# A change to a kernel

A Trainium2 kernel in raw Bass. Each change is traced through the code before it is run; then its result is given, and at the end why.

## The inputs

From the reference program:

~~~python
D_MODEL = 1024
BATCH = 1
SEQ = 256
DEPTH = 2
N_MIXERS = 4
D_FF = 2816
EPS = 1e-6
S5_GROUP = 16
S5_GROUPS = D_MODEL // S5_GROUP
S5_STATE = 64
DT_MIN = 1e-3
DT_MAX = 1e-1
CONV_W = 31
GM_CHUNK = 128
GM_E = 2 * D_MODEL
GM_HEADS = 8
HEAD_DIM = 64
AT_HEADS = D_MODEL // HEAD_DIM
PATTERNS = ((128, 1), (512, 4), (2048, 16))
N_PATTERNS = len(PATTERNS)
BLOCK = 128
NUM_BUCKETS = 32
MAX_DISTANCE = 2048
N_A_LAYERS = DEPTH // 2
N_B_LAYERS = DEPTH - N_A_LAYERS
ALPHA = (2.0 * DEPTH) ** 0.25
BETA = (8.0 * DEPTH) ** -0.25
LN_EPS = 1e-5
NEG_INF = -1e30
RET_HEADS = 4
RET_QK_DIM = D_MODEL // RET_HEADS
RET_V_DIM = 2 * D_MODEL // RET_HEADS
RET_CHUNK = 128
RET_IN = 2 * RET_HEADS * RET_QK_DIM + 2 * RET_HEADS * RET_V_DIM
NSA_HEADS = 16
NSA_GROUPS = 4
NSA_REP = NSA_HEADS // NSA_GROUPS
NSA_HEAD_DIM = D_MODEL // NSA_HEADS
N_BRANCH = 3
CMP_STRIDE = 16
CMP_LEN = 2 * CMP_STRIDE
CMP_HIDDEN = 256
SLC_BLOCK = 64
SLC_TOPK = 16
WINDOW = 512
Q_BLOCK = 128
PEER_HEADS = 8
def setup_inputs(seed=0):
    out = dict(first_inputs(seed))
    for name, value in second_inputs(seed + 1).items():
        if name != "x":
            out[name + "_2"] = value
    return out
def setup_inputs(seed=0):
    import zlib
    import numpy as np
    out = dict(_drawn_inputs(seed))
    spreads = {}
    factors = {'s5_a_re': 200.0,
     's5_b_glu': 8.0,
     'cv_b_in': 6.198,
     'cv_dw_b': 3.854,
     'cv_ln_b': 6.541,
     'cv_b_out': 4.499,
     'ada_b_2': 3.247,
     'kv_ada_b_2': 29.218,
     'cmp_pe_2': 8.0,
     'cmp_b1_2': 64.0,
     's5_a_im': 15.884,
     's5_log_dt': 15.933,
     's5_b_re': 23.762,
     's5_b_im': 24.406,
     's5_c_re': 23.658,
     's5_c_im': 24.693}
    for name, (base, spread) in spreads.items():
        noise = np.random.default_rng([zlib.crc32(name.encode()), seed]).standard_normal(out[name].shape)
        drawn = base * np.exp(spread * noise) if base else spread * noise
        out[name] = jnp.asarray(drawn.astype(out[name].dtype))
    for name, factor in factors.items():
        out[name] = (out[name] * factor).astype(out[name].dtype)
    return out
~~~

## The kernel

This version passes the check below. Parts that the changes do not touch are left out, as marked.

~~~python
from contextlib import ExitStack, contextmanager, nullcontext
import numpy as np
import concourse.bass as bass
from concourse import mybir
ALU = mybir.AluOpType
ACT = mybir.ActivationFunctionType
AX = mybir.AxisListType
F32 = mybir.dt.float32
F32R = mybir.dt.float32r
U32 = mybir.dt.uint32
I32 = mybir.dt.int32
P = 128
# ... lines 13 to 15 left out
TT = T // P
# ... lines 17 to 42 left out
N_RET, N_PEER0, N_KV, N_NSA, N_PEER1 = range(5)
NORMS = ((1, 0, None), (4, 3, 0), (7, 6, 1), (9, 8, 1), (12, 11, 2))
# ... lines 45 to 68 left out
class Ring:
    def __init__(self, k, total):
        self.k, self.total = k, total
        self.landed = [k.nc.alloc_semaphore(f"landed{j}") for j in range(RING)]
        self.hi_done = k.nc.alloc_semaphore("hi_done")
        self.lo_done = k.nc.alloc_semaphore("lo_done")
        self.used = k.nc.alloc_semaphore("used")
        self.early = k.nc.alloc_semaphore("early")
        self.issued = self.next = self.n_early = self.split_to = 0
    def take(self, n):
        first = self.next
# ... lines 80 to 87 left out
    def wait_used(self, eng, n, more=0):
# ... lines 89 to 139 left out
def stage(k, names, on=False):
    nc = k.nc
    k.stages += 1
    sems = {n: nc.alloc_semaphore(f"{n}_{k.stages}") for n in names.split()}
    k.opened += list(sems.values())
    if k.block is None:
        k.blocks = ExitStack()
        k.block = k.blocks.enter_context(nc.Block(no_gpsimd_drain=True))
    yield sems, k.block
    if on:
        return
    @k.block.gpsimd
    def _(pool):
        pool.drain()
    k.blocks.close()
    k.block, sems, k.opened = None, k.opened, []
    numbers = sorted(x.num for x in sems)
    begin = 0
    for at in range(1, len(numbers) + 1):
        if at == len(numbers) or numbers[at] != numbers[at - 1] + 1:
            nc.gpsimd.sem_clear(range(numbers[begin], numbers[at - 1] + 1))
            begin = at
    for x in k.cleared:
        nc.release_semaphore(x)
    k.cleared = sems
class Steps:
    def __init__(self, eng, sem):
        self.eng, self.sem, self.n = eng, sem, 0
# ... lines 168 to 185 left out
        first = full * unroll
    else:
        first = unroll
# ... lines 189 to 191 left out
    at = COLS[name]
# ... lines 193 to 238 left out
    return k.hT[:, lo, :, :].rearrange("p c t -> p (c t)")[:, 0:n * m].rearrange("p (c t) -> p c t", c=n)
def products(pe, out, a, b, start, stop):
    for x, y in ((0, 0), (0, 1), (1, 0)):
# ... lines 242 to 247 stand in the diff
        k, gate, ln_g, ln_b, out = self.k, self.gate, self.ln_g, self.ln_b, self.out
        leaving = Leaving(k, s, last)
        rows = out.rearrange("(a p) n -> p a n", p=P)
# ... lines 251 to 255 left out
        def _(sp):
            sp.dma_start(k.row[:, 0, :], k.dram["rows"][ROWS[ln_g]]).then_inc(s["g_in"], 16)
            sp.dma_start(k.row[:, 1, :], k.dram["rows"][ROWS[ln_b]]).then_inc(s["b_in"], 16)
            for n, (tt, cols) in enumerate(pieces):
                sp.wait_ge(s["l_normed"], n + 1)
                sp.dma_start(rows[:, tt, cols], k.x[:, tt, cols]).then_inc(s["out_done"], 16)
            sp.wait_ge(s["out_done"], 16 * len(pieces))
        @block.scalar
        def _(act):
            for tt in range(TT):
                act.wait_ge(s["l_moments"], tt + 1)
                act.activation(root(tt), aggr(tt)[:, 1:2], ACT.Sqrt, bias=k.eps[:, 2:3]).then_inc(s["l_rooted"], 1)
        @block.vector
        def _(v):
            st = Steps(v, s["l_dve"])
# ... lines 271 to 284 left out
            def centre(tt):
                if tt == 0:
                    v.wait_ge(s["g_in"], 16)
                st.done(v.scalar_tensor_tensor(k.tmp[:, tt, :], k.x[:, tt, :], aggr(tt)[:, 0:1], k.row[:, 0, :],
                                               ALU.subtract, ALU.mult))
                v.wait_ge(s["l_rooted"], tt + 1)
                st.link(v.reciprocal(inverse(tt), root(tt)))
            def finish(tt, cols):
                v.scalar_tensor_tensor(k.x[:, tt, cols], k.tmp[:, tt, cols], inverse(tt), k.row[:, 1, cols],
                                       ALU.mult, ALU.add).then_inc(s["l_normed"], 1)
# ... lines 295 to 298 left out
            v.wait_ge(s["b_in"], 16)
# ... lines 300 to 303 left out
            finish(*pieces[1])
            finish(*pieces[2])
def row_at(k, n):
# ... lines 307 to 314 stand in the diff
    def ready(self, eng, tt, half):
        if tt == 0:
            eng.wait_ge(self.s["rows_in"], half + 1)
# ... lines 318 to 324 left out
class PostNorm:
    def __init__(self, k, s, leaving, coef, biased=False):
        self.k, self.s, self.leaving, self.coef, self.biased = k, s, leaving, coef, biased
    def at(self, n):
        return self.k.stat[:, n:n + 1]
    def half(self, ap, h):
        return ap[:, h * HALF:(h + 1) * HALF]
    def y(self, tt, h):
        return self.half(self.k.tmp[:, tt, :], h) if self.biased else self.k.ps[:, 2 * tt + h, :]
    def yg(self, tt):
        return self.k.big[:, 2048 + 1024 * tt:3072 + 1024 * tt]
    def squares(self, act, tt):
# ... lines 337 to 346 left out
        act.activation(self.at(4 + tt), self.at(2 * tt + 1), ACT.Sqrt, scale=1.0 / self.coef ** 2,
                       bias=self.at(6 + tt)).then_inc(s["l_rooted"], 1)
    def gains(self, v, tt):
        k, s = self.k, self.s
        if self.biased:
            for h in range(2):
                self.leaving.ready(v, tt, h)
                v.tensor_tensor(self.y(tt, h), k.ps[:, 2 * tt + h, :], self.half(row_at(k, 1), h), ALU.add).then_inc(s["l_biased"], 1)
            v.wait_ge(s["l_biased"], 2 * tt + 2)
        for h in range(2):
            v.wait_ge(s["l_squared"], 2 * tt + h + 1)
            if h == 0:
                v.tensor_scalar(self.at(6 + tt), self.at(2 * tt), 1.0 / self.coef ** 2, EPS / self.coef ** 2,
                                ALU.mult, ALU.add).then_inc(s["l_bias"], 1)
            v.tensor_tensor(self.half(self.yg(tt), h), self.y(tt, h), self.half(row_at(k, 0), h), ALU.mult).then_inc(s["l_gained"], 1)
    def update(self, v, st, tt, halves):
        k, s = self.k, self.s
        v.wait_ge(s["l_gained"], 2 * tt + 2)
        v.wait_ge(s["l_rooted"], tt + 1)
        st.link(v.reciprocal(self.at(8 + tt), self.at(4 + tt)))
        for cols in halves:
            v.scalar_tensor_tensor(k.x[:, tt, cols], self.yg(tt)[:, cols], self.at(8 + tt), k.x[:, tt, cols], ALU.mult,
# ... lines 369 to 377 stand in the diff
        return self.k.ps[:, self.bank[kc], (kc % 2) * T:(kc % 2) * T + T]
# ... lines 379 to 384 stand in the diff
        @block.scalar
        def _(act):
            norm.squares(act, 0)
            norm.squares(act, 1)
            act.wait_ge(s["l_updated"], 1)
            act.activation(k.ps[:, 4:6, :].rearrange("p b n -> p (b n)"), k.x[:, 0, :], ACT.Square, scale=1.0 / 32,
                           accum_out=at(10)).then_inc(s["l_xsquared"], 1)
            act.wait_ge(s["l_xsquared"], 1)
            act.activation(at(14), at(10), ACT.Sqrt, bias=k.eps[:, 0:1]).then_inc(s["l_xrooted"], 1)
            for h in range(2):
                act.wait_ge(s["l_updated"], 2 + h)
                act.activation(k.ps[:, 4 + h, :], norm.half(k.x[:, 1, :], h), ACT.Square, scale=1.0 / 32,
                               accum_out=at(11 + h)).then_inc(s["l_xsquared"], 1)
            act.wait_ge(s["l_xsquared"], 3)
            act.wait_ge(s["l_xbias"], 1)
            act.activation(at(15), at(12), ACT.Sqrt, bias=at(13)).then_inc(s["l_xrooted"], 1)
        @block.vector
        def _(v):
            st = Steps(v, s["l_dve"])
            v.wait_ge(k.w.early, k.w.n_early)
            norm.gains(v, 0)
            norm.update(v, st, 0, WHOLE)
            norm.gains(v, 1)
# ... lines 408 to 414 stand in the diff
        def _(pe):
            leaving.warm(pe, LEAVE_WARM)
    def enter_left(self, s, block, first, done):
        k, pre = self.k, self.pre
        root, inv = k.stat[:, 15:16], k.stat[:, 17:18]
        @block.scalar
        def _(act):
            for kc in range(KC):
                act.wait_ge(s["e_turned"], self.banks(kc))
                act.activation(k.hT[:, 0, kc, :], self.turned(kc), ACT.Copy, scale=col(k, "norm_pre", pre * KC + kc)).then_inc(s["e_hi"], 1)
# ... lines 425 to 430 stand in the diff
            for kc in range(KC):
                v.wait_ge(s["e_hi"], self.of_bank(kc))
                v.scalar_tensor_tensor(k.hT[:, 1, kc, :], self.turned(kc), col(k, "norm_pre", pre * KC + kc),
# ... lines 434 to 439 stand in the diff
                pe.wait_ge(s["e_normed"], 1 + kc // (KC // 2))
                last = pe.transpose(self.turned(kc)[:, P:T], k.tmp[:, 1, kc * P:(kc + 1) * P], k.ident[:, :])
                if self.of_bank(kc) == kc + 1:
                    last.then_inc(s["e_turned"], 1)
# ... lines 444 to 447 left out
    def enter(self, s, block, first, done):
        if self.left:
            self.enter_left(s, block, first, done)
            return
        k, post, pre = self.k, self.post, self.pre
        mean_y, mean_x, root_y, root_x, inv_y, inv_x = (lambda tt, at=at: k.stat[:, at + tt:at + tt + 1]
                                                        for at in (0, 2, 4, 6, 8, 10))
        y = lambda tt: k.tmp[:, tt, :] if self.bias else k.ps[:, 2 * tt:2 * tt + 2, :].rearrange("p b n -> p (b n)")
# ... lines 456 to 488 left out
            st = Steps(v, s["e_dve"])
# ... lines 490 to 493 left out
                v.tensor_tensor(half(yg(tt), h), src, half(row_at(k, 0), h), ALU.mult).then_inc(s["e_gained"], 1)
# ... lines 495 to 519 left out
                v.tensor_scalar(k.tmp[:, tt, :], k.x[:, tt, :], inv_x(tt), None, ALU.mult).then_inc(s["e_normed"], 1)
# ... lines 521 to 533 left out
class FirstEntry(Entry):
    def __init__(self, k, pre, landed):
        super().__init__(k, pre)
        self.splits_first, self.landed = True, landed
    def enter(self, s, block, first, done):
        k, pre = self.k, self.pre
# ... lines 540 to 557 left out
            st = Steps(v, s["e_dve"])
# ... lines 559 to 561 left out
                v.tensor_scalar(k.tmp[:, tt, :], k.x[:, tt, :], inv(tt), None, ALU.mult).then_inc(s["e_normed"], 1)
# ... lines 563 to 568 left out
        def _(pool):
            at = ScanLayout(k)
            pool.wait_ge(s["e_lo"], KC)
# ... lines 572 to 576 left out
        def _(pe):
            pe.wait_ge(self.landed["ident_in"], 16)
            for tt in range(TT):
                pe.wait_ge(s["e_normed"], tt + 1)
                for kc in range(KC):
                    last = pe.transpose(self.turned(kc)[:, tt * P:(tt + 1) * P], k.tmp[:, tt, kc * P:(kc + 1) * P], k.ident[:, :])
                    if tt == TT - 1 and self.of_bank(kc) == kc + 1:
                        last.then_inc(s["e_turned"], 1)
def ln_row(k, n):
    return k.big[:, 28672 + 1024 * n:29696 + 1024 * n]
def ln_loads(k, gate, which=None):
    loads = [(ln_row(k, 0), bc(k.mod_rows[gate:gate + 1, :], [P, D]))]
    if which:
# ... lines 590 to 602 stand in the diff
        root, inv, off = (lambda tt, at=at: k.stat[:, at + tt:at + tt + 1] for at in (4, 8, 10))
        aggr = lambda tt: k.stat[:, 12 + 2 * tt:14 + 2 * tt]
        stats = lambda tt: k.stat[:, 16 + 12 * tt:28 + 12 * tt]
        @block.scalar
        def _(act):
            if not self.ln:
                norm.squares(act, 0)
                norm.squares(act, 1)
                return
            for tt in range(TT):
                act.wait_ge(s["l_moments"], tt + 1)
                act.activation(root(tt), aggr(tt)[:, 1:2], ACT.Sqrt, bias=k.eps[:, 2:3]).then_inc(s["l_rooted"], 1)
                if tt == 0:
                    act.wait_ge(s["l_inverse"], 1)
                    act.activation(k.x[:, 0, :], k.x[:, 0, :], ACT.Identity, scale=inv(0), bias=off(0)).then_inc(s["l_normed"], 1)
        @block.vector
        def _(v):
            st = Steps(v, s["l_dve"])
# ... lines 621 to 628 left out
            def gated(tt):
# ... lines 630 to 645 left out
            v.scalar_tensor_tensor(off(0), aggr(0)[:, 0:1], -1.0, inv(0), ALU.mult, ALU.mult).then_inc(s["l_inverse"], 1)
# ... lines 647 to 655 left out
        at = kc // 2 % 2 * T
# ... lines 657 to 659 left out
    def enter(self, s, block, first, done):
        k, ln = self.k, self.ln
# ... lines 662 to 669 left out
        def _(act):
            for tt in range(0 if self.left else TT):
# ... lines 672 to 677 left out
                else:
# ... lines 679 to 682 left out
                    act.activation(root(tt), mean_y(tt), ACT.Sqrt, scale=1.0 / self.coef ** 2,
                                   bias=k.eps[:, 1:2]).then_inc(s["e_rooted"], 1)
            for n in range(done, 2):
                k.w.split_hi(act, first + n)
            def even(kc):
                act.wait_ge(s["e_turned"], kc // 4 + 1)
                act.activation(self.value(kc), self.turned(kc), ACT.Identity, scale=k.gain[:, self.norm, 0, kc:kc + 1],
                               bias=k.gain[:, self.norm, 1, kc:kc + 1]).then_inc(s["e_value"], 1)
            def high(kc):
                if kc % 2:
                    act.wait_ge(s["e_odd"], kc // 2 + 1)
                else:
                    act.wait_ge(s["e_value"], kc // 2 + 1)
                act.activation(k.hT[:, 0, kc, :], self.value(kc), ACT.Copy).then_inc(s["e_hi"], 1)
# ... lines 697 to 702 left out
                    even(kc + 4)
        @block.vector
        def _(v):
# ... lines 706 to 711 stand in the diff
                                        ALU.mult).then_inc(s["e_normed"], 1)
            elif ln:
                def gated(tt):
                    for h in range(2):
                        st.done(v.tensor_tensor(half(k.tmp[:, tt, :], h), k.ps[:, 2 * tt + h, :], half(ln_row(k, 0), h), ALU.mult))
                def moments(tt):
                    st.wait()
                    st.link(v.scalar_tensor_tensor(k.x[:, tt, :], k.x[:, tt, :], ALPHA, k.tmp[:, tt, :], ALU.mult, ALU.add))
# ... lines 720 to 722 left out
                    v.bn_aggr(aggr(tt), stats(tt)).then_inc(s["e_squared"], 1)
                gated(0)
                moments(0)
                gated(1)
                v.wait_ge(s["e_rooted"], 1)
                v.wait_ge(s["e_squared"], 1)
                st.link(v.reciprocal(inv(0), root(0)))
                v.scalar_tensor_tensor(off(0), aggr(0)[:, 0:1], -1.0, inv(0), ALU.mult, ALU.mult).then_inc(s["e_inverse"], 1)
# ... lines 731 to 734 left out
                v.tensor_scalar(k.x[:, 1, :], k.x[:, 1, :], aggr(1)[:, 0:1], inv(1), ALU.subtract, ALU.mult).then_inc(s["e_normed"], 1)
            else:
                def gain(tt, h):
                    v.tensor_tensor(half(yg(tt), h), k.ps[:, 2 * tt + h, :], half(row_at(k, 0), h), ALU.mult).then_inc(s["e_gained"], 1)
# ... lines 739 to 743 left out
                v.wait_ge(s["e_gained"], 4)
                for tt in range(TT):
                    v.wait_ge(s["e_rooted"], tt + 1)
                    st.link(v.reciprocal(inv(tt), root(tt)))
                    v.scalar_tensor_tensor(k.x[:, tt, :], yg(tt), inv(tt), k.x[:, tt, :], ALU.mult,
                                           ALU.add).then_inc(s["e_updated"], 1)
            for kc in range(KC):
                if kc % 2 == 0:
                    v.wait_ge(s["e_turned"], kc // 4 + 1)
                    v.tensor_scalar(self.value(kc + 1), self.turned(kc + 1), k.gain[:, self.norm, 0, kc + 1:kc + 2],
                                    k.gain[:, self.norm, 1, kc + 1:kc + 2], ALU.mult, ALU.add).then_inc(s["e_odd"], 1)
                v.wait_ge(s["e_hi"], kc + 1)
                v.tensor_tensor(k.hT[:, 1, kc, :], self.value(kc), k.hT[:, 0, kc, :].bitcast(F32), ALU.subtract).then_inc(s["e_lo"], 1)
        @block.tensor
        def _(pe):
            if not self.left:
# ... lines 760 to 766 stand in the diff
                        pe.wait_ge(s["e_squared"], 2)
                else:
                    pe.wait_ge(s["e_updated"], tt + 1)
                    pe.wait_ge(s["e_rooted"], 2)
                for kc in range(KC):
                    if self.left and ln:
                        pe.wait_ge(s["e_normed"], 1 + kc // (KC // 2))
                    last = pe.transpose(self.turned(kc)[:, tt * P:(tt + 1) * P], k.x[:, tt, kc * P:(kc + 1) * P], k.ident[:, :])
                    if tt == TT - 1 and kc % 4 == 3:
                        last.then_inc(s["e_turned"], 1)
    def rows(self, v, s, f):
        k = self.k
        if self.ln and 2 <= f < 2 + 2 * TT:
            n, tt = (f - 2) // TT, (f - 2) % TT
            if n:
                v.wait_ge(s["e_rows"], tt + 1)
            v.tensor_tensor(k.x[:, tt, :], k.x[:, tt, :], ln_row(k, 1 + n), ALU.add if n else ALU.mult).then_inc(s["e_rows"], 1)
    def more_columns(self, act, s, kc):
        k, (norm, columns) = self.k, self.more
        act.activation(columns[:, kc, :], self.turned(kc), ACT.Identity, scale=k.gain[:, norm, 0, kc:kc + 1],
# ... lines 787 to 793 stand in the diff
        self.k, self.src, self.other, self.more, self.cleared = k, src, other, None, cleared
    def enter(self, s, block, first, done):
        k, src, other = self.k, self.src, self.other
# ... lines 797 to 824 left out
                v.tensor_tensor(k.hT[:, 1, kc, :], src[:, kc, :], k.hT[:, 0, kc, :].bitcast(F32), ALU.subtract).then_inc(s["e_lo"], 1)
GIVEN = 2
class GivenEntry(SplitEntry):
    given, lo_first = GIVEN, 2
# ... lines 829 to 840 left out
                v.tensor_tensor(k.hT[:, 1, kc, :], src[:, kc, :], k.hT[:, 0, kc, :].bitcast(F32), ALU.subtract).then_inc(s["e_lo"], 1)
# ... lines 842 to 845 left out
def splitting(k, block, first, n, after=None, act_first=None, entry=None, ahead=0, beside=None, leave=None, root=True):
    done = k.w.split_before(first)
# ... lines 848 to 862 left out
        if ahead and root:
            load_root_table(k, act)
    @block.vector
# ... lines 866 to 871 stand in the diff
            for f in range(n):
                if f + AHEAD < n + ahead:
                    k.w.split_lo(v, first + f + AHEAD)
                beside(v, f)
        else:
            rounds(v, n + ahead - AHEAD, RING, tile)
        if beside:
            for f in range(n, n + 3):
                beside(v, f)
# ... lines 881 to 940 left out
        for tt in range(TT):
# ... lines 942 to 944 left out
    for tt in range(TT):
        for at, (n, lhsT, gated) in enumerate(tiles):
# ... lines 947 to 958 left out
    def part(at, tt, half, used=False):
# ... lines 960 to 976 left out
def project_columns(k, n, evacuate, early=(), entry=None, ahead=0, finish=None, root=True):
    first = k.w.take(n)
    with stage(k, "stored " + (entry.sems if entry else "")) as (s, block):
# ... lines 980 to 985 left out
        def _(pe):
            def tile(f, j, i):
                if not known(f) or f >= 4:
                    pe.wait_ge(s["stored"], f - 3)
# ... lines 990 to 994 left out
                column_product(k, pe, first + j, k.ps[:, 4 + j % 4, 0:T], i,
                               s["e_lo"] if entry and known(f) and f == 0 else None)
            rounds(pe, n, RING, tile)
        def after(act, f):
            k.w.wait_used(act, first + f)
            evacuate(act, f, k.ps[:, 4 + f % 4, 0:T]).then_inc(s["stored"], 1)
            if entry and entry.more and f >= n - KC // 2:
                for kc in range(2 * (f - n) + KC, 2 * (f - n) + KC + 2):
                    entry.more_columns(act, s, kc)
        def finished(v, f):
            if f >= 3:
                v.wait_ge(s["stored"], f - 2)
# ... lines 1007 to 1018 stand in the diff
        def _(sp):
            k.w.stream(sp, (), late)
        @block.tensor
        def _(pe):
            for f in range(n - 2 if leave else n):
                g, kc = f // KC, f % KC
                if g >= 2 and kc == 0:
                    pe.wait_ge(s["stored"], 4 * (g - 1))
                if entry and f >= entry.given:
                    pe.wait_ge(s["e_lo"], f + 1 - entry.given)
# ... lines 1029 to 1031 left out
            if leave:
                last_row_products(k, pe, [(first + f, lambda lo, tt, f=f: part(f, lo)[:, tt * P:(tt + 1) * P],
                                           (s["e_lo"], f + 1 - entry.given)) for f in (n - 2, n - 1)],
                                  lambda tt, half: k.ps[:, 2 * tt + half, :], s)
            if behind:
# ... lines 1037 to 1046 left out
        splitting(k, block, first, n, after if evacuate else None, ahead=ahead, entry=entry,
                  beside=beside and (lambda v, f: beside(v, s["beside"], f)), leave=leave, root=not behind)
# ... lines 1049 to 1052 left out
class ModAccumulation:
    sems = "mod_bias mod_used mod_landed0 mod_landed1 mod_landed2 mod_landed3"
    def __init__(self, k, first_row, rows, at):
        self.k, self.row, self.rows, self.n = k, first_row, rows, KC * rows
        self.acc = [k.big[:, at + D * r:at + D * r + D] for r in range(rows)]
        self.issued = self.summed = 0
    def tile(self, m):
        at = MOD_AT + D * (m % MOD_BUFS)
# ... lines 1061 to 1098 left out
MOD_SEMS = "m_summed m_out m_turned m_columns m_stored m_gain"
class ModSums:
    def __init__(self, k, parts, kept, bank, norms, s):
        self.k, self.kept, self.bank, self.norms, self.s = k, kept, bank, norms, s
        self.rows = [(p.row + r, p.acc[r]) for p in parts for r in range(p.rows)]
        self.gates = [(n, row) for n, (row, acc) in enumerate(self.rows) if row in GATES]
        self.first = self.rows[0][0]
# ... lines 1106 to 1145 left out
    def stored(self, sp):
        sp.wait_ge(self.s["m_stored"], 16 * len(self.gates))
    def gpsimd(self, pool):
# ... lines 1149 to 1151 left out
        for n in self.norms:
            scale, shift, ln = NORMS[n]
# ... lines 1154 to 1164 left out
class HeldUps:
    def __init__(self, k, n, func, dst, bank, s):
        self.k, self.n, self.func, self.dst, self.bank, self.s = k, n, func, dst, bank, s
        self.first = k.w.take(n)
# ... lines 1169 to 1187 left out
def held_downs(k, items, src, s, block, lo_in_order, summed, ready, gelus, weights):
    first = k.w.take(items)
# ... lines 1190 to 1218 left out
    def _(pool):
        def item(f, j):
# ... lines 1221 to 1224 left out
            pool.tensor_tensor(k.gatedT[:, j % 2, 0, :], a, bc(k.iota[:, 0:1], [P, T]), ALU.subtract).then_inc(s["held_hi"], 1)
            pool.wait_ge(s["held_hi"], f + 1)
            pool.tensor_tensor(k.gatedT[:, j % 2, 1, :], a, k.gatedT[:, j % 2, 0, :].bitcast(F32),
                               ALU.subtract).then_inc(s["held"], 1)
        for f in range(items):
            item(f, f % 2)
def gated_mlp(k, items, ups, func, factor, early=(), start=True, beside=None, entry=None, ahead=0, late=(), paired=True, within=None, ready=None, leave=None):
    per = ups + 1
    deep = 4 // ups if paired else 4
# ... lines 1234 to 1238 left out
    first = k.w.take(n_tiles)
    steady = first + 2 * ups
    BODY = 4
# ... lines 1242 to 1249 stand in the diff
                done = 1
        @block.sync
        def _(sp):
            if beside:
                beside.loads(sp, s)
# ... lines 1255 to 1258 left out
        def _(pe):
            def up(f, j, n, i):
                if not known(f) or f >= deep:
                    pe.wait_ge(s["up_sum" if paired else "multiplied"], f - deep + 1)
                if entry and paired and ups == 2 and known(f) and f == 0:
                    entering_products(k, pe, n, lambda t: bank(0, t)[:, 0:T], lambda t: bank(0, t)[:, T:2 * T], s)
                    return
                for u in range(ups):
                    columns = s["e_lo"] if entry and known(f) and f == 0 and u == 0 else None
# ... lines 1268 to 1387 left out
                v.tensor_tensor(k.acted[:, j % 2, :], k.acted[:, j % 2, :], factor(f, j), ALU.mult).then_inc(s["multiplied"], 1)
# ... lines 1389 to 1415 left out
def ffn(k, i, j, entry, leave, early=(), beside=None, ahead=AHEAD, paired=True):
# ... lines 1417 to 1423 left out
class ScanLayout:
    def __init__(self, k):
        big = k.big
        of_tiles = lambda at: big[:, at:at + 4096].rearrange("p (s m) -> p s m", s=ST)
        self.into = [of_tiles(2048 + 4096 * n) for n in range(2)]
        self.turned = [of_tiles(10240 + 4096 * n) for n in range(2)]
        self.outof = [of_tiles(18432 + 4096 * n) for n in range(2)]
        self.cos, self.sin = (big[:, 26624 + 2048 * n:28672 + 2048 * n].rearrange("p (s q) -> p s q", s=ST) for n in range(2))
        self.cx = [big[:, 30720 + 1024 * n:31744 + 1024 * n].rearrange("p (s h) -> p s h", s=ST) for n in range(2)]
        self.inner = self.turned[0]
        self.u = big[:, 0:2048].rearrange("p (c t) -> p c t", c=KC)
        self.y = big[:, 14336:16384].rearrange("p (c t) -> p c t", c=KC)
        self.chunks = k.tmp[:, :, :].rearrange("p a n -> p (a n)").rearrange("p (s q) -> p s q", s=ST)
        self.mag4 = k.gain[:, :, :, :].rearrange("p a b c -> p (a b c)")[:, 0:ST]
        picks = k.pickT[:, :, :].rearrange("p a n -> p (a n)")
        acted = k.acted[:, :, :].rearrange("p b t -> p (b t)")
        self.skip = [acted, picks[:, 0:512]]
        self.mult = picks[:, 512:768]
        self.work = [big[:, 2048 + 512 * g:2560 + 512 * g] for g in range(8)]
        self.z = [big[:, 6144 + 512 * g:6656 + 512 * g] for g in range(8)]
class ScanTables:
    sems = "bc_in dt_exp mag_exp red sines zeroed table summed placed"
    def __init__(self, k, landed):
        big = k.big
        self.k, self.par, self.at, self.landed = k, s5_par(k), ScanLayout(k), landed
        self.bc_in = [big[:, 4096 + 512 * n:4608 + 512 * n].rearrange("p (s h) -> p s h", s=ST) for n in range(4)]
        self.terms = [big[:, 6144 + 1024 * n:7168 + 1024 * n].rearrange("p (n s h) -> p n s h", n=2, s=ST) for n in range(2)]
        self.pairs = [big[:, 4096 + 1024 * n:5120 + 1024 * n].rearrange("p (n s h) -> p n s h", n=2, s=ST) for n in range(2)]
        self.sums = [[big[:, 8192 + 1024 * b + 512 * n:8704 + 1024 * b + 512 * n].rearrange("p (s h) -> p s h", s=ST) for n in range(2)]
                     for b in range(2)]
        self.prod = big[:, 6144:7168].rearrange("p (s q) -> p s q", s=ST)
        blocks_of = lambda dst, slot: [(dst, slot + GH * h, h) for h in range(2)]
        self.places = ([blocks_of(self.at.turned, 32 * (STEP - 1 - n)) for n in range(STEP)] +
                       [blocks_of(self.at.outof, 32 * n) for n in range(STEP)])
        self.pieces = None
# ... lines 1459 to 1462 left out
        for m, at, begin, end in ((0, 0, 16, 28), (1, 0, 28, 32), (1, 1, 0, 8), (2, 1, 8, 20), (3, 1, 20, 32)):
# ... lines 1464 to 1498 left out
        for dst, at, h in self.places[b]:
# ... lines 1500 to 1511 left out
        k, par, at = self.k, self.par, self.at
        st = Steps(v, s["table"])
        q = lambda n: par[:, n, :]
        tt = lambda o, a, b, op: st.link(v.tensor_tensor(q(o), q(a), q(b), op))
# ... lines 1516 to 1634 left out
    at = ScanLayout(k)
    into, turned, outof, inner, chunks = at.into, at.turned, at.outof, at.inner, at.chunks
    cols_of = lambda name, n: k.cols[:, COLS[name]:COLS[name] + n]
    first = k.w.take(KC)
# ... lines 1639 to 1679 left out
        splitting(k, block, first, KC, after, entry=entry, ahead=AHEAD)
        to = chunks.rearrange("p (c j) q -> p c j q", j=4)
# ... lines 1682 to 1847 left out
    first = k.w.take(KC)
# ... lines 1849 to 1877 left out
                v.tensor_tensor(yT[:, f, :], yT[:, f, :], uT[:, f, :], ALU.mult).then_inc(s["gated"], 1)
# ... lines 1879 to 1893 left out
def conv(k, mods, entry, leave):
# ... lines 1895 to 1912 left out
    n_tiles = 2 * KC
    first = k.w.take(n_tiles)
# ... lines 1915 to 1921 stand in the diff
        @block.sync
        def _(sp):
            def gated(sp):
                sp.wait_ge(s["gated_v"], len(CONV_VECTOR))
                sp.wait_ge(s["gated_p"], len(CONV_GPSIMD + CONV_TENSOR))
            k.w.stream(sp, (), row_loads(k, "post11", "cv_b_out"), gated)
            mod.stored(sp)
        @block.tensor
        def _(pe):
            slots = mod.slots()
            for f in range(n_tiles):
                if f >= 4:
                    pe.wait_ge(s["stored"], f - 3)
# ... lines 1935 to 1941 left out
            pe.wait_ge(s["stored"], n_tiles)
# ... lines 1943 to 1971 left out
        def _(act):
            def store(f):
                c, gate = f // 2, f % 2
                k.w.wait_used(act, first + f)
                act.activation((g if gate else a)[:, c, :], k.ps[:, 4 + f % 4, 0:T], ACT.Sigmoid if gate else ACT.Identity,
                               bias=col(k, "cv_b_in", c + KC * gate)).then_inc(s["stored"], 1)
# ... lines 1978 to 2011 left out
            left, turn = True, 0
            while left:
                left = False
                for more in (ahead, work):
                    for _ in more:
                        left = True
# ... lines 2018 to 2032 left out
            def silu(c):
                act.wait_ge(s["normed"], c + 1)
                act.activation(sq[:, c, :], z[:, c, :], ACT.Silu, scale=col(k, "cv_ln_g", c),
                               bias=col(k, "cv_ln_b", c)).then_inc(s["silued"], 1)
# ... lines 2037 to 2059 left out
        def _(v):
# ... lines 2061 to 2092 left out
            def norm(c):
# ... lines 2094 to 2106 left out
        def _(pool):
# ... lines 2108 to 2111 left out
            def gated(c):
# ... lines 2113 to 2168 left out
class RetentionScores:
    sems = " scored decayed"
    def __init__(self, k, qk, dec, prob, heads, evacuated=0):
        self.k, self.qk, self.dec, self.prob, self.heads, self.evacuated = k, qk, dec, prob, heads, evacuated
# ... lines 2173 to 2194 left out
def retention_core(k, mods, qk, val, gate, dec, prob, leave):
# ... lines 2196 to 2199 left out
    first = k.w.take(n_tiles)
# ... lines 2201 to 2205 left out
    inverse = lambda h: k.stat[:, 24 + 2 * (h % 2):26 + 2 * (h % 2)]
    bank = lambda h, tt: 4 + 2 * (h % 2) + tt
    columns = lambda h, tt: out[:, tt, 512 * h:512 * h + 512]
# ... lines 2209 to 2215 stand in the diff
        def _(sp):
            k.w.stream(sp, (), ln_loads(k, 2, "00"))
            mod.stored(sp)
# ... lines 2219 to 2340 left out
            moments(3)
            columns_lo(2)
            columns_lo(3)
# ... lines 2344 to 2350 stand in the diff
    keys = big[:, 4096:6144].rearrange("p (c n) -> p c n", c=16)
    sc_ = big[:, 6144:10240].rearrange("p (t c n) -> p t c n", t=TT, c=16)
    comb = big[:, 10240:10240 + TT * PH * N_PAIRS].rearrange("p (r n) -> p r n", n=N_PAIRS)
# ... lines 2354 to 2369 left out
    one1 = k.tmp[:, 0, :].rearrange("p (g q i) -> p g q i", g=2, q=4)
    one2 = k.tmp[:, 1, :].rearrange("p (g q i) -> p g q i", g=2, q=4)
    func = ACT.Gelu_apprx_tanh
# ... lines 2373 to 2379 stand in the diff
        def _(sp):
            k.w.stream(sp)
        @block.gpsimd
        def _(pool):
            beside.lo_parts(pool, AHEAD, HELD + AHEAD)
        @block.tensor
        def _(pe):
            for tt in range(TT):
                for g in range(4):
                    if tt:
                        pe.wait_ge(s["stored"], g + 1)
# ... lines 2391 to 2394 left out
            beside.tensor(pe)
# ... lines 2396 to 2622 left out
def other_columns(k):
    return k.big[:, 18432:20480].rearrange("p (c t) -> p c t", c=KC)
def shared_kv(k, entry):
# ... lines 2626 to 2641 left out
    project_columns(k, 8, keep, entry=entry, ahead=AHEAD, root=False)
    first = k.w.take(4)
    with stage(k, "blocked") as (s, block):
# ... lines 2645 to 2665 left out
        def beside(v, f):
            for m in range(6 * f - 6, 6 * f) if 1 <= f <= 2 else range(12, 16) if f == 3 else ():
                blocked(v, 1, m)
        splitting(k, block, first, 4, after, ahead=AHEAD, beside=beside, root=False)
# ... lines 2670 to 2673 left out
    first = k.w.take(8)
# ... lines 2675 to 2677 left out
    with stage(k, "blocks_hi blocks_lo w2_in rows turned gelued spread zeroed multiplied") as (s, block):
# ... lines 2679 to 2713 left out
        def _(act):
# ... lines 2715 to 2724 left out
            for c in range(2):
                act.wait_ge(s["turned"], c + 1)
                for h in range(2):
                    act.activation(hid[:, c, h, :], k.ps[:, 2 + c, h * NB:(h + 1) * NB], ACT.Gelu_apprx_tanh,
                                   bias=col(k, "cmp_b1", 2 * c + h)).then_inc(s["gelued"], 1)
# ... lines 2730 to 2756 left out
def nsa(k, leave):
# ... lines 2758 to 2801 left out
    with stage(k, names) as (s, block):
# ... lines 2803 to 3006 left out
        def _(act):
            def expose(i):
# ... lines 3009 to 3013 left out
                for b in range(2):
                    act.activation(pr[:, m, b * nk:(b + 1) * nk], score_bank(i)[:, b * nk:(b + 1) * nk], ACT.Exp,
                                   bias=small[:, m, 2 + b:3 + b], accum_out=small[:, m, 4 + b:5 + b]).then_inc(s["exped"], 1)
# ... lines 3017 to 3061 left out
def build(nc, dram, out, total):
    with ExitStack() as ctx:
# ... lines 3064 to 3067 left out
        k.cleared, k.opened, k.block = [], [], None
# ... lines 3069 to 3072 left out
        k.tmp = sb("tmp", [P, TT, D])
# ... lines 3074 to 3096 left out
        with stage(k, "x0_in x1_in cols_in ident_in iota_in par_in eps_in cleared", on=True) as (landed, block):
# ... lines 3098 to 3118 left out
            def _(sp):
                for tt in range(TT):
                    sp.dma_start(k.x[:, tt, :], k.dram["x_in"][tt * P:(tt + 1) * P]).then_inc(s[f"x{tt}_in"], 16)
                sp.dma_start(k.ident[:, :], k.dram["ident_in"]).then_inc(s["ident_in"], 16)
                sp.dma_start(k.cols[:, :], k.dram["cols_in"]).then_inc(s["cols_in"], 16)
# ... lines 3124 to 3133 stand in the diff
            lambda: ffn(k, 1, 0, to_ffn10, to_conv, beside=mods[1]), lambda: conv(k, mods[:2], to_conv, to_ffn11),
            lambda: ffn(k, 1, 1, to_ffn11, to_ret, beside=mods[2]), lambda: retention(k, mods[2:], to_ret, to_peer0),
            lambda: peer(k, 0, to_peer0, ln_loads(k, 5, "01"), AHEAD, to_kv),
            lambda: (shared_kv(k, to_kv), nsa(k, to_peer1)),
            lambda: peer(k, 1, to_peer1, ln_loads(k, 13), 0, LastNorm(k, ln_row(k, 0), "ln_g11", "ln_b11", out)),
# ... lines 3139 to 3255 left out
~~~

## The check

Each version is built for the chip and then run in the instruction-level simulator with its race detector on. The run must end, and the outputs must be finite and agree with the reference within bounds. A version can fail by a data race, a semaphore race, a deadlock, NaN or inf, wrong values, a read of memory that it has not written, or a refusal by the build. The simulator fills memory that was never written with NaN and refuses most reads of bytes that still belong to an earlier tile. The race detector takes semaphore waits and drains, with what follows from them, as order. Queue order serves between TensorE's matmuls and transposes, except in the row-tile case below; on another engine it does not order a compute instruction's write after an earlier compute instruction's read, whatever the distance. It also counts as data races, when nothing orders them, two engines on one PSUM bank and 32-partition quadrant, reads included; two matmuls from different row tiles of one tiling mode into one bank and quadrant; and two Pool instructions in which different Q7 cores both read or both write the same 16 partitions, the cores being counted from each operand's start partition. A wait on an engine's compute instruction covers its earlier compute instructions. Most reads of SBUF or PSUM bytes last written under another tensor's name are refused, padding included.

## Change 1, to the kernel above

~~~diff
--- before.py
+++ after.py
@@ -242,6 +242,8 @@
         last = pe.matmul(out, a(x), b(y), start=start and x + y == 0, stop=stop and x == 1)
     return last
 class LastNorm:
+    joined = False
+    leave_sems = " rows_in l_dve l_rooted l_moments l_normed g_in b_in out_done"
     def __init__(self, k, gate, ln_g, ln_b, out):
         self.k, self.gate, self.ln_g, self.ln_b, self.out = k, gate, ln_g, ln_b, out
     def leave(self, s, block, last):
@@ -307,8 +309,8 @@
     return k.big[:, 1024 * n:1024 * n + 1024]
 def row_loads(k, *names):
     return [(row_at(k, n), k.dram["rows"][ROWS[name]]) for n, name in enumerate(names)]
-LEAVE_SEMS = (" rows_in l_biased l_squared l_bias l_gained l_rooted l_updated l_xsquared l_xbias l_xrooted l_normed"
-              " l_moments l_inverse l_dve g_in b_in out_done")
+LEAVE_POST = " rows_in l_dve l_squared l_bias l_gained l_rooted l_updated"
+LEAVE_LN = " rows_in l_dve l_rooted l_moments l_inverse l_normed"
 class Leaving:
     def __init__(self, k, s, last):
         self.k, self.s, self.last = k, s, last
@@ -369,9 +371,15 @@
                                    ALU.add).then_inc(s["l_updated"], 1)
 WHOLE, IN_HALVES = (slice(0, D),), (slice(0, HALF), slice(HALF, D))
 class Entry:
-    sems = "e_biased e_gained e_squared e_rooted e_updated e_normed e_turned e_hi e_lo e_dve"
-    def __init__(self, k, pre, post=False, coef=1.0, bias=False):
+    @property
+    def sems(self):
+        return "e_normed e_turned e_hi e_lo e_dve" + ("" if self.left else " e_biased e_gained e_squared e_rooted e_updated")
+    @property
+    def leave_sems(self):
+        return LEAVE_POST + " l_xsquared l_xbias l_xrooted l_normed" + (" l_biased" if self.bias else "")
+    def __init__(self, k, pre, post=False, coef=1.0, bias=False, joined=False):
         self.k, self.pre, self.post, self.coef, self.bias, self.more = k, pre, post, coef, bias, None
+        self.joined = joined
         self.left = self.splits_first = False
     bank = (0, 1, 2, 2, 3, 3, 7, 7)
     def turned(self, kc):
@@ -379,6 +387,7 @@
     def leave(self, s, block, last):
         k = self.k
         self.left = True
+        self.of_leave = s
         leaving = Leaving(k, s, last)
         norm = PostNorm(k, s, leaving, self.coef, self.bias)
         at = norm.at
@@ -408,7 +417,7 @@
             norm.update(v, st, 1, IN_HALVES)
             v.wait_ge(s["l_xrooted"], 1)
             st.link(v.reciprocal(at(16), at(14)))
-            v.tensor_scalar(k.tmp[:, 0, :], k.x[:, 0, :], at(16), None, ALU.mult)
+            v.tensor_scalar(k.tmp[:, 0, :], k.x[:, 0, :], at(16), None, ALU.mult).then_inc(s["l_normed"], 1)
             v.wait_ge(s["l_xsquared"], 2)
             v.tensor_scalar(at(13), at(11), 1.0, EPS, ALU.mult, ALU.add).then_inc(s["l_xbias"], 1)
         @block.tensor
@@ -425,6 +434,8 @@
         @block.vector
         def _(v):
             st = Steps(v, s["e_dve"])
+            if self.joined:
+                v.wait_ge(self.of_leave["l_xrooted"], 2)
             st.link(v.reciprocal(inv, root))
             for cols in IN_HALVES:
                 v.tensor_scalar(k.tmp[:, 1, cols], k.x[:, 1, cols], inv, None, ALU.mult).then_inc(s["e_normed"], 1)
@@ -434,6 +445,8 @@
                                        k.hT[:, 0, kc, :].bitcast(F32), ALU.mult, ALU.subtract).then_inc(s["e_lo"], 1)
         @block.tensor
         def _(pe):
+            if self.joined:
+                pe.wait_ge(self.of_leave["l_normed"], 1)
             for kc in range(KC):
                 pe.transpose(self.turned(kc)[:, 0:P], k.tmp[:, 0, kc * P:(kc + 1) * P], k.ident[:, :])
             for kc in range(KC):
@@ -590,13 +603,20 @@
         loads += [(ln_row(k, 1), k.dram["rows"][ROWS["ln_g" + which]]), (ln_row(k, 2), k.dram["rows"][ROWS["ln_b" + which]])]
     return loads
 class ModEntry:
-    sems = "e_gained e_squared e_rooted e_updated e_inverse e_normed e_turned e_value e_odd e_hi e_lo e_dve e_rows"
-    def __init__(self, k, norm, ln=True, coef=1.0, more=None):
-        self.k, self.norm, self.ln, self.coef, self.more = k, norm, ln, coef, more
+    @property
+    def sems(self):
+        return ("e_normed e_turned e_value e_odd e_hi e_lo e_dve e_rows" +
+                ("" if self.left else " e_gained e_squared e_rooted e_updated e_inverse"))
+    @property
+    def leave_sems(self):
+        return LEAVE_LN if self.ln else LEAVE_POST
+    def __init__(self, k, norm, ln=True, coef=1.0, more=None, joined=False):
+        self.k, self.norm, self.ln, self.coef, self.more, self.joined = k, norm, ln, coef, more, joined
         self.left = False
     def leave(self, s, block, last, stored=None):
         k = self.k
         self.left = True
+        self.of_leave = s
         leaving = Leaving(k, s, last)
         norm = PostNorm(k, s, leaving, self.coef)
         half = norm.half
@@ -706,6 +726,9 @@
             st = Steps(v, s["e_dve"])
             if self.left:
                 if ln:
+                    if self.joined:
+                        v.wait_ge(self.of_leave["l_rooted"], 2)
+                        v.wait_ge(self.of_leave["l_moments"], 2)
                     st.link(v.reciprocal(inv(1), root(1)))
                     for cols in IN_HALVES:
                         v.tensor_scalar(k.x[:, 1, cols], k.x[:, 1, cols], aggr(1)[:, 0:1], inv(1), ALU.subtract,
@@ -760,7 +783,9 @@
                 warm(k, pe, first, WARM_LN if ln else WARM)
             for tt in range(1 if ln and self.left else 0, TT):
                 if self.left:
-                    pass
+                    if self.joined and not ln:
+                        pe.wait_ge(self.of_leave["l_gained"], 2 * TT)
+                        pe.wait_ge(self.of_leave["l_updated"], tt + 1)
                 elif ln:
                     pe.wait_ge(s["e_normed"], tt + 1)
                     if tt:
@@ -787,7 +812,7 @@
                        bias=k.gain[:, norm, 1, kc:kc + 1])
 class SplitEntry:
     sems = "e_sum e_func e_hi e_lo"
-    given, lo_first = 0, 1
+    given, lo_first, joined = 0, 1, False
     def part(self, kc, lo):
         return self.k.hT[:, lo, kc, :]
     def __init__(self, k, src, other=None, cleared=()):
@@ -866,6 +891,8 @@
     def _(v):
         def tile(f, j, i):
             k.w.split_lo(v, first + AHEAD + j, i)
+        if joins(entry):
+            v.wait_ge(k.w.lo_done, 2 * (first + done))
         for m in range(done, AHEAD):
             k.w.split_lo(v, first + m)
         if beside:
@@ -1007,12 +1034,14 @@
                 finish(v, f - 3)
         beside = finished if finish else (lambda v, f: entry.rows(v, s, f)) if isinstance(entry, ModEntry) else None
         splitting(k, block, first, n, after, entry=entry, ahead=ahead, beside=beside, root=root)
+def joins(norm):
+    return bool(norm) and norm.joined
 def project_rows(k, groups=1, evacuate=None, start=True, stop=True, ahead=0, late=(), entry=None, beside=None, leave=None, behind=None):
     n = KC * groups
     first = k.w.take(n)
     part = entry.part if entry else lambda kc, lo: k.hT[:, lo, kc, :]
-    names = "stored beside " + (entry.sems if entry else "") + (LEAVE_SEMS if leave else "") + (behind.sems if behind else "")
-    with stage(k, names) as (s, block):
+    names = "stored beside " + (entry.sems if entry else "") + (leave.leave_sems if leave else "") + (behind.sems if behind else "")
+    with stage(k, names, joins(leave)) as (s, block):
         if entry:
             entry.enter(s, block, first, k.w.split_before(first))
         @block.sync
@@ -1242,8 +1271,8 @@
     done = k.w.split_before(first)
     done_hi = max(done, 2) if entry else done
     k.w.split_to = first + n_tiles + ahead
-    names = ["activated multiplied gated_hi gated" + (" low_out up_sum" if paired else "") + (LEAVE_SEMS + " last_hi last_lo" if leave else "")] + [x.sems for x in (beside, entry) if x]
-    with (nullcontext(within) if within else stage(k, " ".join(names))) as (s, block):
+    names = ["activated multiplied gated_hi gated" + (" low_out up_sum" if paired else "") + (leave.leave_sems + " last_hi last_lo" if leave else "")] + [x.sems for x in (beside, entry) if x]
+    with (nullcontext(within) if within else stage(k, " ".join(names), joins(leave))) as (s, block):
         if entry:
             entry.enter(s, block, first, done)
             if isinstance(entry, FirstEntry):
@@ -1915,7 +1944,7 @@
     down = k.w.take(KC)
     names = ("stored zero_v zero_p gated_v gated_p tap_v product tap_p diagonal tap_t chunk_v chunk_p chunk_t mean_in centred squared_ var_in rooted"
              " inverse normed silued hi lo ")
-    with stage(k, names + Entry.sems + " " + MOD_SEMS + LEAVE_SEMS) as (s, block):
+    with stage(k, names + entry.sems + " " + MOD_SEMS + leave.leave_sems, joins(leave)) as (s, block):
         entry.enter(s, block, first, k.w.split_before(first))
         mod = ModSums(k, mods, big[:, 26624:27648], 2, (N_RET, N_PEER0, N_KV, N_NSA), s)
         k.w.split_to = down + KC + AHEAD
@@ -2209,7 +2238,7 @@
     def turned(kc):
         return k.ps[:, bank(kc // 4, kc % 4 // 2), kc % 2 * T:kc % 2 * T + T]
     names = "scored decayed summed moments rooted inverted centred scaled turned hi lo dve " + MOD_SEMS
-    with stage(k, names + LEAVE_SEMS) as (s, block):
+    with stage(k, names + leave.leave_sems, joins(leave)) as (s, block):
         mod = ModSums(k, mods, k.tmp[:, 0, :], 0, (N_PEER1,), s)
         scores = RetentionScores(k, qk, dec, prob, range(2, RH))
         @block.sync
@@ -2344,7 +2373,7 @@
         leave.leave(s, block, first + n_tiles - 1, mod.stored)
 PEER_SEMS = ("scored stored dve maxed exped picked turned picks_in " + HELD_SEMS +
              " placed first second_v second_p second_a far scattered act_stored weighted extra_done extra_gelu extra_weighted"
-             " held_hi held activated multiplied gated_hi gated low_out up_sum last_hi last_lo" + LEAVE_SEMS)
+             " held_hi held activated multiplied gated_hi gated low_out up_sum last_hi last_lo")
 def peer(k, layer, entry, late, ahead, leave):
     big = k.big
     qT = big[:, 0:4096].rearrange("p (c t) -> p c t", c=16)
@@ -2373,7 +2402,7 @@
     project_columns(k, 16, lambda act, f, ps: act.activation(qT[:, f, :], ps, ACT.Copy),
                     [(keys, k.dram["peer_keys"][layer])], entry=entry, ahead=AHEAD, root=False)
     iota = k.ps[:, 7, 0:P]
-    with stage(k, PEER_SEMS) as (s, block):
+    with stage(k, PEER_SEMS + leave.leave_sems, joins(leave)) as (s, block):
         beside = HeldUps(k, HELD, func, W[:, PK - HELD:, :], 6, s)
         extra = k.w.take(EXTRA)
         @block.sync
@@ -3124,10 +3153,11 @@
                 k.w.stream(sp)
                 sp.dma_start(k.iota[:, :], k.dram["iota_in"]).then_inc(s["iota_in"], 16)
         mods = [ModAccumulation(k, *rows) for rows in (MOD_FFN01, MOD_FFN10, MOD_FFN11)]
-        to_s5, to_ffn01, to_ffn10, to_conv = Entry(k, 1, True, 0.5), Entry(k, 2, True), Entry(k, 3, True, 0.5), Entry(k, 4, True, 0.5)
-        to_ffn11, to_ret = Entry(k, 5, True, bias=True), ModEntry(k, N_RET, ln=False, coef=0.5)
-        to_peer0 = ModEntry(k, N_PEER0)
-        to_kv, to_peer1 = ModEntry(k, N_KV, more=(N_NSA, other_columns(k))), ModEntry(k, N_PEER1)
+        to_s5, to_ffn01 = Entry(k, 1, True, 0.5), Entry(k, 2, True, joined=True)
+        to_ffn10, to_conv = Entry(k, 3, True, 0.5), Entry(k, 4, True, 0.5, joined=True)
+        to_ffn11, to_ret = Entry(k, 5, True, bias=True), ModEntry(k, N_RET, ln=False, coef=0.5, joined=True)
+        to_peer0 = ModEntry(k, N_PEER0, joined=True)
+        to_kv, to_peer1 = ModEntry(k, N_KV, more=(N_NSA, other_columns(k))), ModEntry(k, N_PEER1, joined=True)
         steps = [
             lambda: ffn(k, 0, 0, FirstEntry(k, 0, landed), to_s5, beside=ScanTables(k, landed), paired=False), lambda: s5(k, to_s5, to_ffn01),
             lambda: ffn(k, 0, 1, to_ffn01, to_ffn10, beside=mods[0]),
~~~

### Trace

1. Hunks in order.
- `LastNorm`: gains `joined = False` and a name list.
- `LEAVE_SEMS`: splits into `LEAVE_POST` and `LEAVE_LN`.
- `Entry`: `sems` and `leave_sems` become properties, and `joined` and `of_leave` appear.
- `Entry.leave`: the `tmp[:,0]` write now increments `l_normed`.
- `enter_left`: Vector waits for `l_xrooted` 2 and TensorE for `l_normed` 1.
- `ModEntry`: the same properties. Vector waits on `l_rooted` and `l_moments`; TensorE waits on `l_gained` and `l_updated`.
- `SplitEntry`: `joined` False.
- `splitting`: Vector waits on `lo_done`.
- `project_rows`, `gated_mlp`, `conv`, `retention_core` and `peer`: stages take `joins(leave)` as `on`.
- `build`: five entries are joined, namely ffn01, conv, ret, peer0 and peer1.

2. What does `on=True` remove? `if on: return` skips `pool.drain()`, `k.blocks.close()` and `sem_clear`. The next `stage` finds `k.block` set and appends to the same engine streams. Every order the block end gave between stages, except between TensorE's own matmuls and transposes, now has to come from a semaphore wait or a drain. Semaphores get fresh allocations, and `k.opened +=` keeps both sets for a later clear. No clear is lost or early.

3. Are all names declared? `Entry.leave` uses `l_squared l_bias l_gained l_rooted l_updated l_xsquared l_xbias l_xrooted l_normed l_dve rows_in`; all are in its list, and `l_biased` comes with bias. `ModEntry` with `ln=False` uses `PostNorm` only, and `LEAVE_POST` covers it. The LN form uses `l_moments l_rooted l_inverse l_normed`, which are present. `LastNorm` has `g_in b_in out_done l_normed l_moments l_rooted`. In the left form the entries use none of `e_gained e_squared e_rooted e_updated e_inverse` in printed lines. `left` is set by `leave` before the next stage evaluates `entry.sems`. Leading blanks are right in the concatenations. This closes for what is printed.

4. Does the semaphore count overflow? Conv has 23 own names, 5 for entry, 6 for `MOD_SEMS` and 12 for leave, making 46. The joined ffn10 adds 6 + 13 + 6 + 5 = 30. Some 47 names of the previous block, 17 of s5's row stage and 30 of ffn01, are held in `k.cleared`. About 123 plus the ring is under the 256 on the core that the Trainium skill's architecture page gives, of which some are reserved.

5. `Entry` joined, s5 to ffn01. Could TensorE overwrite banks still being read? `turned(kc)` goes to banks 0,1,2,2,3,3,7,7. TensorE waits `l_normed` 1, Vector's `tmp[:,0]` write. Before it on Vector stand `gains(v,0)` and `gains(v,1)`, the product-bank readers, and Vector waited `l_squared` up to 4, so ScalarE's squares are read out too. ScalarE may still write banks 4 and 5 for the `x` squares; transposes do not touch those. Later products wait `e_hi`, a ScalarE instruction after those squares. Closed.

6. Is `stat[:,15]` ready for `reciprocal(inv, root)`? ScalarE's first `l_xrooted` is `at(14)` and its second is `at(15)`; Vector waits 2. ScalarE had waited `l_updated` 3, so the `k.x[:,1]` update by Vector is complete for `tmp[:,1]`. `hT` writes wait `e_turned`, which follows all of TensorE's earlier reads of `hT`. Closed.

7. `ModEntry`, `ln=False`, ffn11 to ret. TensorE waits `l_gained` 4 before any transpose, then `l_updated` 1 and 2. Each `l_gained` follows an `l_squared` wait, so both reading engines are past the product banks. `k.x[:,tt,:]` is complete. Closed.

8. `ModEntry` with LN, ret to peer0 and nsa to peer1. Vector waits `l_rooted` 2 (`root(1)`) and `l_moments` 2 (`aggr(1)`). TensorE starts at tt=1 and takes `e_normed` 1 and 2, which follow those waits. Closed for the norm data.

9. `splitting`: Vector waits `lo_done` for 2*(first+done). That orders other low-part writers before Vector's first. The increments per tile are in left-out ring lines, so the count is not judged.

10. What else starts a joined stage, without the norm chain? Sync and GpSimd received no new wait anywhere in the diff. Retention to peer0: Sync ends with `k.w.stream(sp, (), ln_loads(k, 2, "00"))` and `mod.stored(sp)`, the latter waiting only for the gate rows' `m_stored`. Next in its queue is `project_columns(..., [(keys, k.dram["peer_keys"][layer])], ...)`, an early DMA into `big[:, 4096:6144]`. `retention_core` keeps `qk`, `val`, `gate`, `dec`, `prob` and `out` outside the ring. Q and K take 16*256 = 4096 columns if all are kept, and the value and gate rows 4096 each. Does anything order the key DMA behind their last readers? Ring slot reuse covers products several tiles back, not the last. Retention's layout is left out, so overlap is not proved, but the only printed barrier between them is gone.

11. ffn10 to conv. Conv's semaphores include `zero_p`, a GpSimd zeroing, and its GpSimd block got no wait on `of_leave`. In ffn10's tail Vector still reads `row_at` at `big[0:2048]` and writes and reads `yg` at `big[2048:4096]`. GpSimd can reach conv's first instruction during that tail. Conv's `ModSums(k, mods[:2], ...)` also takes in `mods[1].acc`, filled beside ffn10. The destination of the zeroing and the waits inside `ModSums` are left out.

12. The shared `early` semaphore: `Entry.leave` waits `k.w.early` for `n_early`, while a joined Sync may issue the next early load. Of the printed calls, only `peer` shows early loads after a join; its predecessors leave through `ModEntry`, whose wait is hidden. Open, and weaker than the memory question.

13. Weighing: PSUM, `tmp`, `x`, `stat` and `hT` hand over with explicit waits. The exposed part is early traffic by Sync and GpSimd into `big`, which the removed block end used to order. The first expected failure is an unordered access there, the key DMA or conv's zeroing and mod accumulators; hidden layouts could close each. If the version passes, the riskiest access is the key DMA at `big[:, 4096:6144]`, and a disjoint retention layout or an order through other waits would save it.

Verdict before the run: it fails with a data race (chance of passing: 43 in 100).

### Result

The version passed the check.

## Why change 1 passed

A near version failed with a semaphore race:

~~~text
SemaphoreRace: DVE (I-15340) increments semaphore 105:lo_done from 756 to 757 and is not ordered after SP (I-29114)'s wait for it >= 754, which can be met by Pool (I-14658) (incremented it to 753), Pool (I-14660) (incremented it to 754) and also by Pool (I-14658) (incremented it to 753) and this update: on hardware the wait may pass after either.
~~~

From that version to this one:

~~~diff
--- before.py
+++ after.py
@@ -813,5 +813,5 @@
 class SplitEntry:
     sems = "e_sum e_func e_hi e_lo"
-    given, lo_first = 0, 1
+    given, lo_first, joined = 0, 1, False
     def part(self, kc, lo):
         return self.k.hT[:, lo, kc, :]
@@ -892,4 +892,6 @@
         def tile(f, j, i):
             k.w.split_lo(v, first + AHEAD + j, i)
+        if joins(entry):
+            v.wait_ge(k.w.lo_done, 2 * (first + done))
         for m in range(done, AHEAD):
             k.w.split_lo(v, first + m)
@@ -1033,6 +1035,6 @@
         beside = finished if finish else (lambda v, f: entry.rows(v, s, f)) if isinstance(entry, ModEntry) else None
         splitting(k, block, first, n, after, entry=entry, ahead=ahead, beside=beside, root=root)
-def joins(leave):
-    return bool(leave) and leave.joined
+def joins(norm):
+    return bool(norm) and norm.joined
 def project_rows(k, groups=1, evacuate=None, start=True, stop=True, ahead=0, late=(), entry=None, beside=None, leave=None, behind=None):
     n = KC * groups
~~~

The place most exposed is `lo_done`, which more than one engine increments. The message names Pool and DVE among them. The lines of the Pool increments it names are not printed: `beside.lo_parts(pool, AHEAD, HELD + AHEAD)` stands in the peer stage, which leaves to `to_kv` or `LastNorm`, neither of them joined, so that block still closes. Once a stage is joined, the `pool.drain()` and `k.blocks.close()` that stood between its Pool increments and the next stage's Vector splits are gone.

The near version shows the result. Pool's two increments take `lo_done` to 753 and 754, SP waits for `>= 754`, and a DVE increment is not ordered after that wait. With one Pool increment and DVE's, the count could also reach 754, so the wait may pass before Pool's second low part is written.

In this version `if joins(entry): v.wait_ge(k.w.lo_done, 2 * (first + done))` stands before `for m in range(done, AHEAD)`. Each tile counts two: all parts of the tiles before `first + done` are in before Vector adds its own. `joined = False` on `SplitEntry` lets `joins(entry)` be asked of every entry class.

The rule that a wait must not be reachable by different increments comes from the check and the message. The data handovers have their own waits: `l_normed`, `l_xrooted`, `l_rooted`, `l_moments`, `l_gained`, `l_updated`. For the early loads and Pool's first instructions the simulator pass shows only that no race is reported; the chip was not run.

The trace in hindsight. Step 9 stopped short. It met the deciding line, `v.wait_ge(k.w.lo_done, 2 * (first + done))`, said only that it "orders other low-part writers before Vector's first", and declined to judge the count. What it said is true, but it did not ask what an unordered Vector increment does to a wait meant for another engine's increments. The guard `joins(entry)` ties the line to the removed barrier, and the factor 2 per tile gives the count.

Steps 10 and 11 took a missing new wait on Sync and GpSimd for a missing order. Overlap of the key DMA with retention's data was assumed, not shown, and the verdict was put on it; the run reports no race there. Step 12's suspicion is likewise absent from the run.

Step 11 also gives too wide a range: `to_conv` has no bias, so ffn10's tail reads only `row_at(k, 0)`, which is `big[0:1024]`, not `big[0:2048]`.

To carry over. When a block boundary between stages is removed, list every semaphore that lives across stages and is raised by more than one engine, and check that an engine's first new increment is ordered after each wait that does not count it, or after the increments which that wait counts.
